# A change to a kernel

A Trainium2 kernel in Tile for eight cores. Each change is traced through the code before it is run; then its result is given, and at the end why.

## The inputs

From the reference program:

~~~python
D_MODEL = 1024
BATCH = 1
SEQ = 512
DEPTH = 2
GRID_W = 64
EPS = 1e-6
Q_BLOCK = 128
ROPE_THETA = 10000.0
NEG_INF = -1e30
N_GROUPS = 4
GROUP_WIDTH = D_MODEL // N_GROUPS
MIX_WIDTH = N_GROUPS * GROUP_WIDTH
D_FF = 256 * ((8 * D_MODEL // 3 + 255) // 256)
NA_HEAD_DIM = 64
NA_HEADS = GROUP_WIDTH // NA_HEAD_DIM
NA_KH = 8
NA_KW = 16
MLA_HEADS = 4
MLA_V = GROUP_WIDTH // MLA_HEADS
MLA_NOPE = 64
MLA_ROPE = 32
MLA_Q_RANK = D_MODEL // 4
MLA_KV_RANK = D_MODEL // 8
DIFF_HEADS = 4
DIFF_V = GROUP_WIDTH // DIFF_HEADS
DIFF_QK = DIFF_V // 2
GQA_HEADS = 4
GQA_KV_HEADS = 2
GQA_DIM = GROUP_WIDTH // GQA_HEADS
T5_BUCKETS = 32
T5_MAX_DIST = 128
A_IN = 3 * NA_HEADS * NA_HEAD_DIM
B_IN = MLA_Q_RANK + MLA_KV_RANK + MLA_ROPE
C_IN = 3 * DIFF_HEADS * DIFF_V
D_IN = (GQA_HEADS + 2 * GQA_KV_HEADS) * GQA_DIM
IN_WIDTH = A_IN + B_IN + C_IN + D_IN
IN_SPLITS = [A_IN, A_IN + B_IN, A_IN + B_IN + C_IN]
kernel_name = 'hybrid_parallel_heads_encoder'
~~~

The reference program's inputs, by name, type and shape, before any split over the cores:

~~~text
x: bfloat16 [1, 512, 1024]
ffn1_norm: bfloat16 [2, 1024]
ffn1_w_gate: bfloat16 [2, 1024, 2816]
ffn1_w_up: bfloat16 [2, 1024, 2816]
ffn1_w_down: bfloat16 [2, 2816, 1024]
mix_norm: bfloat16 [2, 1024]
w_in: bfloat16 [2, 1024, 2464]
na_q_norm: bfloat16 [2, 64]
na_k_norm: bfloat16 [2, 64]
na_rpb: bfloat16 [2, 4, 15, 31]
na_beta: bfloat16 [2, 256]
mla_q_lat_norm: bfloat16 [2, 256]
mla_w_uq: bfloat16 [2, 256, 384]
mla_kv_lat_norm: bfloat16 [2, 128]
mla_w_ukv: bfloat16 [2, 128, 512]
mla_q_norm: bfloat16 [2, 96]
mla_k_norm: bfloat16 [2, 96]
mla_beta: bfloat16 [2, 256]
diff_q_norm: bfloat16 [2, 32]
diff_k_norm: bfloat16 [2, 32]
diff_lambda: bfloat16 [2, 4, 32]
diff_subln: bfloat16 [2, 64]
gqa_q_norm: bfloat16 [2, 64]
gqa_k_norm: bfloat16 [2, 64]
gqa_beta: bfloat16 [2, 256]
w_out: bfloat16 [2, 1024, 1024]
ffn2_norm: bfloat16 [2, 1024]
ffn2_w_gate: bfloat16 [2, 1024, 2816]
ffn2_w_up: bfloat16 [2, 1024, 2816]
ffn2_w_down: bfloat16 [2, 2816, 1024]
final_norm: bfloat16 [2, 1024]
t5_bias: bfloat16 [32, 4]
~~~

## The kernel

This version passes the check below. Parts that the changes do not touch are left out, as marked.

~~~python
import math
from contextlib import ExitStack
import ml_dtypes
import numpy as np
import concourse.bass as bass
import concourse.tile as tile
from concourse import mybir
BF = mybir.dt.bfloat16
F32 = mybir.dt.float32
HF = mybir.dt.float16
AF = mybir.ActivationFunctionType
ALU = mybir.AluOpType
# ... lines 13 to 82 left out
    same = (p[:, None] % 32 == p[None] % 32).astype(np.float32)
# ... lines 84 to 93 left out
def kernel(tc: tile.TileContext, ins: dict, outs: list) -> None:
# ... lines 95 to 110 left out
    with es:
# ... lines 112 to 114 left out
        w1 = es.enter_context(tc.sbuf_pool(name="w1", bufs=1))
# ... lines 116 to 120 left out
        def behind(*engines):
            st = ExitStack()
            for e in engines:
                prev = next((i for i in reversed(nc.cur_bb.bb.instructions) if i.engine == e), None)
                if prev is not None:
                    st.enter_context(tc.issue_after(prev))
            return st
        PE, DVE, ACT, POOL = (
            mybir.EngineType.PE, mybir.EngineType.DVE, mybir.EngineType.Activation, mybir.EngineType.Pool,
# ... lines 130 to 207 left out
        idh = K.tile([128, 128], HF, name="idh")
# ... lines 209 to 221 left out
        G2 = w1.tile([64, 128], BF, name="grow2")
# ... lines 223 to 228 left out
        oh = w1.tile([32, 1024], BF, name="oh", tag="oh")
        t5 = w1.tile([32, 1], BF, name="t5")
        rm = w1.tile([128, 2, 2, 2, 32], F32, name="rm")
        rg = w1.tile([128, 2, 2, 2, 64], F32, name="rg", tag="rg")
        gm = w1.tile([128, 2, 2, DEPTH, 32], BF, name="gm")
        gg = w1.tile([128, 2, 2, DEPTH, 64], BF, name="gg")
        rp = w1.tile([128, DEPTH, 465], BF, name="rp")
        lp = w1.tile([128, DEPTH, 4, 32], BF, name="lp")
# ... lines 237 to 263 left out
        def rope_loads():
            ld(rg[:], c_gqa[bass.ds(pid, 1), :, :].rearrange("o p (h s i f) -> (o p) h s i f", h=2, s=2, i=2))
# ... lines 266 to 269 left out
                    nc.gpsimd.tensor_copy(sw(t, 1)[:, :, z, :], sw(t, 0)[:, :, 1 - z, :])
        def bias_loads():
            ld(fl[:], c_flags[bass.ds(pid, 1), :, :].rearrange("o b x -> (o b) x"))
            ld(oh[:], c_oh[bass.ds(pid, 1), :, :].rearrange("o b x -> (o b) x"))
            ld(rp[:], ins["na_rpb"].rearrange("l o a b -> o l (a b)").to_broadcast([128, DEPTH, 465]))
        def late_loads():
            ld(mk[:], c_mask[bass.ds(pid, 1), :, :, :].rearrange("o p q c -> (o p) q c"))
            ld(lp[:], ins["diff_lambda"][:, :, :].unsqueeze(0).to_broadcast([128, DEPTH, 4, 32]))
            for c in range(4):
                ld(
                    gf[32 * c : 32 * c + 32],
                    ins["final_norm"][:, 256 * c : 256 * c + 256].unsqueeze(0).to_broadcast([32, DEPTH, 256]),
                )
        def gc(name, l):
            o, n = {"ffn1": (8 * l, 8), "mix": (16 + 8 * l, 8), "ffn2": (32 + 8 * l, 8), "lat": (48 + 3 * l, 3),
                    "y0": (56 + 4 * l, 4), "y1": (64 + 4 * l, 4)}[name]
            return gcol[:, o : o + n]
        gx = K.tile([128, DEPTH, 2], F32, name="gx")
        nlam = K.tile([128, DEPTH], F32, name="nlam")
        B5 = K.tile([128, 2, 512], BF, name="B5")
        BN = [K.tile([128, 2, 512], BF, name=f"BN{l}") for l in range(DEPTH)]
        MTa = K.tile([128, DEPTH, 2, 2, 2, 32], HF, name="MT")
        GTa = K.tile([128, DEPTH, 2, 2, 2, 64], HF, name="GT")
        MT = [MTa[:, l] for l in range(DEPTH)]
        GT = [GTa[:, l] for l in range(DEPTH)]
        sT = [K.tile([128, 8, 96], HF, name=f"sT{h}") for h in range(2)]
        sM = K.tile([96, 8, 2, 48], HF, name="sM")
        pads = [w1.tile([128, 15, 128], BF, name=f"pad{l}", tag=f"pad{l}") for l in range(DEPTH)]
        frow = w1.tile([128, 1024], BF, name="frow", tag="frow")
        def setup_zero():
            for t in sT:
                nc.gpsimd.memset(t[64:128, :, 48:96], 0.0)
            for t in pads:
                nc.gpsimd.memset(t[:], 0.0)
        def setup_pads(l):
            if True:
                rv = rp[:, l, :].rearrange("p (a b) -> p a b", a=15)
                nc.vector.tensor_scalar(pads[l][:, :, 48:79], rv, fl[:, 0:1], None, op0=ALU.mult)
                lo = pads[l][:, :, 64:95]
                nc.vector.scalar_tensor_tensor(lo, rv, fl[:, 1:2], lo, op0=ALU.mult, op1=ALU.add)
        def setup_pads_pool(l):
            rv = rp[:, l, :].rearrange("p (a b) -> p a b", a=15)
            nc.gpsimd.tensor_scalar(pads[l][:, :, 48:79], rv, fl[:, 0:1], None, op0=ALU.mult)
            nc.gpsimd.tensor_scalar(rv, rv, fl[:, 1:2], None, op0=ALU.mult)
            lo = pads[l][:, :, 64:95]
            nc.gpsimd.tensor_tensor(lo, lo, rv, op=ALU.add)
        def setup_t5():
            t5r = raws["t5r"]
            for j in range(2):
                fp = psum(PM, [128, 512], F32, "m")
                nc.tensor.matmul(fp[:], t5r[:], oh[:, 512 * j : 512 * j + 512], start=True, stop=True)
                nc.scalar.copy(frow[:, 512 * j : 512 * j + 512], fp[:])
        def scratch_write(l):
            return ld(
                bass.AP(tensor=dna[l], offset=0, ap=[[16 * 3072 + 128, 8], [3073, 16], [1, 1920]]),
                pads[l][:].rearrange("p a b -> p (a b)"),
            )
        def scratch_t5():
            ld(bass.AP(tensor=d5, offset=0, ap=[[16 * 2048 + 64, 8], [2049, 16], [1, 1024]]), frow[:])
        raws = {}
        def scratch_read(l):
            raws[l] = w1.tile([128, 2, 512], BF, name=f"rawN{l}", tag=f"pad{l}")
            for qt in range(2):
                ld(
                    raws[l][:, qt].rearrange("p (r c) -> p r c", r=8),
                    bass.AP(tensor=dna[l], offset=7 * 128 + 63 - 32 * qt, ap=[[3072, 128], [128, 8], [1, 64]]),
                )
            if l == 0:
                raws["5"] = w1.tile([128, 2, 512], BF, name="raw5", tag="frow")
                ld(raws["5"][:], bass.AP(tensor=d5, offset=511, ap=[[2048, 128], [-32, 2], [1, 512]]))
        def setup_gains():
            gps = psum(PM, [128, 64], BF, "m")
            nc.tensor.transpose(gps[:], G2[:], ident[0:64, 0:64])
            nc.vector.tensor_copy(gcol[:, 16:80], gps[:])
            for i, r, p0, p1, s in (
                (0, 56, 0, 64, 8.0), (0, 56, 64, 128, 32**0.5), (1, 60, 0, 64, 96**0.5), (1, 60, 64, 128, 1.0),
            ):
                nc.vector.scalar_tensor_tensor(
                    gx[p0:p1, :, i], gcol[p0:p1, 16 + r : 18 + r], s, gcol[p0:p1, 18 + r : 20 + r], op0=ALU.mult, op1=ALU.mult
                )
# ... lines 350 to 360 stand in the diff
        def keys(t, qt, hf):
            return t[:, qt].rearrange("p (R h t a) -> p h t R a", h=2, t=2, a=16)[:, hf]
        def in_order(t, qt, hf):
            return t[:, qt, 256 * hf : 256 * hf + 256].rearrange("p (t R a) -> p t R a", t=2, R=8)
        def setup_na(l):
            for qt in range(2):
                for hf in range(2):
                    mv = mk[:, qt, 32 * hf : 32 * hf + 32].rearrange("p (t a) -> p t a", t=2)
                    nc.vector.tensor_tensor(
                        in_order(BN[l], qt, hf), keys(raws[l], qt, hf), mv.unsqueeze(2).to_broadcast([128, 2, 8, 16]), op=ALU.add
                    )
        def setup_b5():
            for qt in range(2):
                for hf in range(2):
                    nc.scalar.copy(in_order(B5, qt, hf), keys(raws["5"], qt, hf))
        def setup_lam():
            pr = w1.tile([128, DEPTH, 2, 32], F32, name="lpr")
            lv = lp[:].rearrange("p l (i j) f -> p l i j f", j=2)
            nc.vector.tensor_tensor(pr[:], lv[:, :, :, 0, :], lv[:, :, :, 1, :], op=ALU.mult)
            ls = w1.tile([128, DEPTH, 2], F32, name="ls")
            nc.vector.tensor_reduce(ls[:], pr[:], axis=AX.X, op=ALU.add)
            le = w1.tile([128, DEPTH, 2], F32, name="le")
            nc.scalar.activation(le[:], ls[:], AF.Exp)
            for l in range(DEPTH):
                li = 0.8 - 0.6 * math.exp(-0.3 * l)
                nc.vector.scalar_tensor_tensor(
                    nlam[:, l : l + 1], le[:, l, 1:2], -li, le[:, l, 0:1], op0=ALU.add, op1=ALU.subtract
                )
        def rsqrt(dst, src, n):
            nc.gpsimd.tensor_tensor(dst, src, mh[:, 0:n], op=ALU.pow)
        def rsqrt_act(dst, src, n):
            t = wk.tile([128, n], F32, name="lnv", tag=f"lnv{n}")
            nc.scalar.activation(t[:], src, AF.Ln)
            nc.scalar.activation(dst, t[:], AF.Exp, scale=-0.5)
        def act_set(name):
            tc.keep_in_program_order(nc.scalar.preload_act_table_set(name))
        wb = {}
        def warm(n):
            wp = wb["b"] if "b" in wb else psum(PM, [128, 128], F32, "m")
            for _ in range(n):
                nc.tensor.matmul(wp[:], idh[:], idh[:], start=True, stop=True)
        nst, r1, c1 = {}, {}, {}
        def n_sq(h, x=None, col=0, gain=None):
            x = xr[h][:] if x is None else x
            ss = wk.tile([128, 2], F32, name="ss", tag=f"ss{h}")
            sq = wk.tile([128, 256], F32, name="sq", tag="sq")
            nc.scalar.activation(sq[:], x, AF.Square, accum_out=ss[:, 0:1])
            nst[h] = dict(ss=ss, x=x)
            if gain is not None:
                xg = wk.tile([128, 256], F32, name="xg", tag=f"xg{h}", bufs=1)
                nc.vector.tensor_tensor(xg[:], x, gain, op=ALU.mult)
                sg = wk.tile([128, 256], F32, name="sgx", tag="sq")
                nc.scalar.activation(sg[:], xg[:], AF.Square, accum_out=ss[:, 1:2])
                nst[h]["xg"] = xg
        def n_mm(h, n=1):
            mp = psum(PM, [128, 2], F32, "m")
            nc.tensor.matmul(mp[:, 0:n], blk[:], nst[h]["ss"][:, 0:n], start=True, stop=True)
            return mp
        def n_ss(h):
            xg = nst[h].get("xg")
            mp = n_mm(h, 1 if xg is None else 2)
            v = wk.tile([128, 4], F32, name="v", tag="v")
            r = wk.tile([128, 2], F32, name="r", tag=f"r{h}")
            nc.vector.tensor_scalar(v[:, 0:1], mp[:, 0:1], EPS, None, op0=ALU.add)
            if xg is None:
                rsqrt(r[:, 0:1], v[:, 0:1], 1)
                nst[h]["r"] = r[:, 0:1]
            else:
                nc.vector.reciprocal(v[:, 2:3], v[:, 0:1])
                nc.vector.tensor_scalar(v[:, 1:2], mp[:, 1:2], v[:, 2:3], EPS, op0=ALU.mult, op1=ALU.add)
                rsqrt(r[:], v[:, 0:2], 2)
                rc = wk.tile([128, 1], F32, name="rc", tag=f"rc{h}")
                nc.vector.tensor_tensor(rc[:], r[:, 0:1], r[:, 1:2], op=ALU.mult)
                nst[h].update(x=xg[:], r=rc[:], rf=r[:, 0:1], r1=r[:, 1:2])
        def n_ss_act(h):
            mp = n_mm(h)
            lv = wk.tile([128, 1], F32, name="lnv", tag="lnv1")
            nc.scalar.activation(lv[:], mp[:, 0:1], AF.Ln, bias=cE[:, 4:5])
            r = wk.tile([128, 1], F32, name="r", tag=f"ra{h}")
            nc.scalar.activation(r[:], lv[:], AF.Exp, scale=-0.5)
            nst[h]["r"] = r[:]
        def n_xs(h, x=None, r=None):
            x = nst[h]["x"] if x is None else x
            r = nst[h]["r"] if r is None else r
            xs = wk.tile([128, 256], HF, name="xs", tag="xs")
            nc.vector.tensor_scalar(xs[:], x, r, None, op0=ALU.mult)
            nst[h]["xs"] = xs
        def n_tp(h, gains, out):
            tp = psum(PM, [128, 2, 128], HF, "m")
# ... lines 450 to 478 left out
        def ffn_ag(l, w, h):
            hT = wk.tile([128, 8, 32], HF, name=f"hT{h}", tag=f"hT{h}")
            n_xs(h)
            n_tp(h, gc(f"ffn{w}", l), hT[:])
            ag = wk.tile([128, 8, 8, 32], HF, name=f"ag{h}", tag=f"ag{h}", bufs=1)
            allgather(ag[:], hT[:], "R p k t -> S p R k t", f"s{h}")
            ags[h] = ag
            if w == 1:
                with behind(DVE):
                    n_keep(h)
        def ffn_gu(l, w, h, after={}):
            wg, wu, wd, _ = F[l, w]
            agv = ags[h][:].rearrange("p R k (t a) -> p k t R a", t=2)
            act = wk.tile([128, 3, 256], HF, name=f"act{h}", tag=f"act{h}", bufs=1)
# ... lines 493 to 509 left out
        def ffn_dn(l, w, h, after={}):
            wd, act = F[l, w][2], acts[h]
            recv = wk.tile([128, 2, 1024], HF, name=f"recv{h}", tag=f"recv{h}", bufs=1)
            pairs = []
            snds = [wk.tile([128, 1024], HF, name="snd", tag="snd", bufs=3) for _ in range(2)]
# ... lines 515 to 568 left out
        def mc_x(l, h):
            hT = wk.tile([128, 8, 32], HF, name=f"mT{h}", tag=f"hT{h}")
            n_tp(h, gc("mix", l), hT[:])
            hd = wk.tile([128, 8, 2, 2, 16], HF, name="hd", tag="hd")
# ... lines 573 to 622 left out
        def mc_latc(l, h):
            L = mx[h]["L"]
            lat = wk.tile([128, 3, 32], HF, name="lat", tag="lat")
            krd = wk.tile([32, 4, 32], HF, name="krd", tag="krd")
# ... lines 627 to 637 left out
        def mc_lT(l, h):
            lat, g = mx[h]["lat"], gc("lat", l)
            lT = wk.tile([128, 3, 32], HF, name="lT", tag="lT")
            nc.vector.tensor_tensor(lT[:], lat[:], g.unsqueeze(2).to_broadcast([128, 3, 32]), op=ALU.mult)
            lD = wk.tile([128, 2, 2, 16], HF, name="lD", tag="lD")
# ... lines 643 to 686 left out
        def mc_nn(h):
            nn = wk.tile([128, 12, 32], HF, name="nn", tag="nn")
# ... lines 689 to 693 left out
        def mc_g(l, h):
            ng = mx[h]["nn"][:, 4:8, :]
            g1 = wk.tile([128, 2, 64], HF, name="g1", tag="g1")
            g2 = wk.tile([128, 2, 64], HF, name="g2", tag="g2")
# ... lines 698 to 707 left out
        def mc_Tn(l, h):
            s4 = sT[h][:].rearrange("p (h e) f -> p h e f", e=2)
            fl_n = mx[h]["nn"][:].rearrange("p g d -> p (g d)")
            tn = psum(PM, [128, 2, 128], HF, "m")
# ... lines 712 to 716 left out
        def mc_Tg(l, h):
            s4 = sT[h][:].rearrange("p (h e) f -> p h e f", e=2)
            tg = psum(PM, [64, 2, 128], HF, "m")
# ... lines 720 to 723 left out
            rT = wk.tile([128, 8, 96], HF, name=f"rT{h}", tag=f"rT{h}", bufs=1)
# ... lines 725 to 745 left out
        def mc_sendV(l, h):
            V, rl = mx[h]["V"], mx[h]["rl"]
            sV = wk.tile([128, 2, 4, 64], HF, name="sV", tag="sV")
# ... lines 749 to 752 left out
            rV = wk.tile([128, 512], HF, name=f"rV{h}", tag=f"rV{h}", bufs=1)
# ... lines 754 to 764 left out
            sh["zr"] = wk.tile([128, 2, 2, 32], F32, name="zr", tag="zr", bufs=1)
            m1 = wk.tile([128, 2, 2, 32], F32, name="m1", tag="m1", bufs=1)
            m2 = wk.tile([128, 2, 2, 32], F32, name="m2", tag="m2", bufs=1)
            nc.gpsimd.tensor_tensor(m1[:], z4[:, :, :, 64:96], MT[l][:, :, 0], op=ALU.mult)
            for z in range(2):
                nc.gpsimd.tensor_tensor(
                    m2[:, :, :, 16 * z : 16 * z + 16], z4[:, :, :, 80 - 16 * z : 96 - 16 * z],
                    MT[l][:, :, 1, :, 16 * z : 16 * z + 16], op=ALU.mult,
                )
            nc.gpsimd.tensor_tensor(sh["zr"][:], m1[:], m2[:], op=ALU.add)
        def mc_mla0(l):
            sz, rl, av, ev = (sh[k] for k in ("sz", "rl", "av", "ev"))
            q = wk.tile([128, 2, 7], F32, name="szq", tag="szq")
            nc.vector.tensor_tensor(q[:, :, 0], rl[:, :, 1], sz[:, :, 3], op=ALU.mult)
            nc.vector.tensor_tensor(q[:, :, 1], q[:, :, 0], q[:, :, 0], op=ALU.mult)
            nc.vector.tensor_scalar(q[:, :, 5], av[:, :, 0], 96 * EPS, None, op0=ALU.mult)
            nc.vector.tensor_scalar(q[:, :, 6], ev[:, :, 3], 96 * EPS, None, op0=ALU.mult)
            sh["q"] = q
        def mc_mla1(l):
            sz, q = sh["sz"], sh["q"]
            nc.vector.tensor_tensor(q[:, :, 1], q[:, :, 1], sz[:, :, 1], op=ALU.mult)
            nc.vector.tensor_tensor(q[:, :, 6], q[:, :, 6], sz[:, :, 2], op=ALU.add)
            nc.vector.tensor_tensor(q[:, :, 3], q[:, :, 5], sz[:, :, 0], op=ALU.add)
            nc.vector.tensor_tensor(q[:, :, 4], q[:, :, 1], q[:, :, 6], op=ALU.add)
            t = wk.tile([128, 2, 2], F32, name="lnz", tag="lnz")
            rz = wk.tile([128, 2, 2], F32, name="rz", tag="rz")
            nc.scalar.activation(t[:], q[:, :, 3:5], AF.Ln)
            nc.scalar.activation(rz[:], t[:], AF.Exp, scale=-0.5)
            sh["rz"] = rz
        def mc_mla2(l):
            zs, zr, q, rz = (sh[k] for k in ("zs", "zr", "q", "rz"))
            rk = wk.tile([128, 2], F32, name="rk", tag="rk")
            mq = wk.tile([128, 2, 2, 96], HF, name="mq", tag="mq", bufs=1)
            nc.gpsimd.tensor_tensor(rk[:], rz[:, :, 1], q[:, :, 0], op=ALU.mult)
            nc.gpsimd.tensor_tensor(
                mq[:, :, :, 64:96], zr[:], rz[:].unsqueeze(3).to_broadcast([128, 2, 2, 32]), op=ALU.mult
            )
            nc.vector.tensor_tensor(
                mq[:, :, 0, 0:64], zs[:, :, 0:64], rz[:, :, 0:1].to_broadcast([128, 2, 64]), op=ALU.mult
            )
            mark["mla"] = nc.gpsimd.tensor_tensor(
                mq[:, :, 1, 0:64], zs[:, :, 96:160], rk[:].unsqueeze(2).to_broadcast([128, 2, 64]), op=ALU.mult
            )
            sh["mq"] = mq
        def mc_sendM(l):
            mq = sh["mq"]
            tm = psum(PM, [96, 2, 2, 128], HF, "m")
            for h in range(2):
                for i in range(2):
                    nc.tensor.transpose(tm[:, h, i, :], mq[:, h, i, :], idh[:])
            m5 = sM[:].rearrange("p (c e) h f -> p c e h f", e=2)
            for h in range(2):
                nc.vector.tensor_copy(m5[:, :, :, h, 0:32], hv(tm[:, h, 1, :]).unsqueeze(2).to_broadcast([96, 4, 2, 32]))
            for h in range(2):
                mark["sM"] = nc.scalar.activation(m5[:, :, :, h, 32:48], he(tm[:, h, 0, :]), AF.Copy, scale=gx[0:96, l, 1:2])
            rM = wk.tile([96, 8, 2, 48], HF, name="rM", tag="rM", bufs=1)
            alltoall([(rM[:].rearrange("p R h f -> p R (h f)"), sM[:].rearrange("p S h f -> p S (h f)"), COLS)], "m0")
            sh["rM"] = rM
        def queries_m(qt):
            Q, qcopy = sh["Q"]
            Q[qt]["m"] = qcopy(96, sh["rM"][:, :, qt, 32:48], "q_m")
        def attention(l):
            (TA, _, _), (TB, _, _) = rx[0], rx[1]
            def qcopy(p1, src, nm, eng=nc.gpsimd):
                q = wk.tile([128, 8, 16], HF, name=nm, tag=nm)
                eng.tensor_copy(q[0:p1], src)
                return q[:].rearrange("p R a -> p (R a)")
            yR = w1.tile([128, 2, 260], HF, name="yR")
            rx[0].append(yR)
            Q = [{}, {}]
            sh["Q"] = Q, qcopy
            def queries(qt, eng):
                Q[qt]["n"] = qcopy(128, rx[qt][0][:, :, 32:48], "q_nd", eng)
                Q[qt]["g"] = qcopy(64, rx[qt][0][0:64, :, 80:96], "q_g", eng)
            queries(0, nc.vector)
            sh["Q1"] = lambda: queries(1, nc.gpsimd)
            maps = [
                ("na", 0, 64, "n", (TA, TB), 0, BN[l], 0, 0),
                ("d0", 64, 96, "n", (TA, TB), 0, B5, 2, 1),
                ("d1", 96, 128, "n", (TA, TB), 0, B5, 2, 1),
# ... lines 845 to 851 stand in the diff
            for qt in range(2):
                state.append(
                    dict(
                        yp=yp2[:, qt], E={}, PT={},
                        ls=wk.tile([128, 8], F32, name="lsum", tag="lsum"),
                        nm=wk.tile([128, 8], F32, name="nmax", tag="nmax"),
                        il=wk.tile([128, 8], F32, name="il", tag="il"),
                    )
                )
            def scores(qt, i):
                nme, p0, p1, q, ks, kc, bias, g, vc = maps[i]
                t = state[qt]
                if nme == "ml":
                    ks = [sh["rM"][:, :, hf] for hf in range(2)]
                q = Q[qt][q]
                S = psum(PG, [128, 512], F32, "g")
                if (qt, i) == (0, 0):
                    for _ in range(12):
                        nc.tensor.matmul(S[:, 0:128], idh[:], idh[:], start=True, stop=True)
                if bias is not None:
                    nc.tensor.matmul(S[:], ident[:], bias[:, qt, :], start=True, stop=False)
                for hf in range(2):
                    kT = ks[hf][p0:p1, :, kc : kc + 32].rearrange("p R (t a) -> p t R a", t=2)
                    mm = nc.tensor.matmul(S[:, 256 * hf : 256 * hf + 256], q[p0:p1, :], kT, start=bias is None, stop=bias is None or hf == 1)
                t["S", i] = S
                if (qt, i) == (0, 0):
                    mark["s0"] = mm
            def maxi(qt, i):
                t = state[qt]
                nc.vector.tensor_reduce(t["nm"][:, i : i + 1], t["S", i][:], axis=AX.X, op=ALU.max, negate=True)
            def expo(qt, i):
                nme, t = maps[i][0], state[qt]
                S = t["S", i]
                Em = wk.tile([128, 512], HF, name="E", tag="E", bufs=5)
                nc.scalar.activation(Em[:], S[:], AF.Exp, bias=t["nm"][:, i : i + 1], accum_out=t["ls"][:, i : i + 1])
                t["E"][nme] = Em
            def inverse(qt, i):
                t = state[qt]
                nc.vector.reciprocal(t["il"][:, i : i + 1], t["ls"][:, i : i + 1])
            def weights(qt, i):
                if maps[i][0] == "d1":
                    t = state[qt]
                    rho = wk.tile([128, 2], F32, name="rho", tag="rho")
                    nc.vector.scalar_tensor_tensor(
                        rho[:, 1:2], t["ls"][:, 1:2], nlam[:, l : l + 1], t["il"][:, 2:3], op0=ALU.mult, op1=ALU.mult
                    )
                    t["rho"] = rho
            def diagonal(qt, i):
                if maps[i][0] == "d1":
                    t = state[qt]
                    t["dg"] = dg = wk.tile([128, 128], HF, name="dg", tag="dg")
                    nc.vector.tensor_scalar(dg[:], idh[:], t["rho"][:, 1:2], None, op0=ALU.mult)
            def transp(qt, i):
                nme = maps[i][0]
                t = state[qt]
                if nme == "d0":
                    return
                if nme == "d1":
                    tp = psum(PM, [128, 4, 128], F32, "m")
                    for kt in range(4):
                        nc.tensor.matmul(tp[:, kt, :], t["E"]["d0"][:, 128 * kt : 128 * kt + 128], idh[:], start=True, stop=False)
                        nc.tensor.matmul(tp[:, kt, :], t["E"]["d1"][:, 128 * kt : 128 * kt + 128], t["dg"][:], start=False, stop=True)
                else:
                    tp = psum(PM, [128, 4, 128], HF, "m")
                    for kt in range(4):
                        nc.tensor.transpose(tp[:, kt, :], t["E"][nme][:, 128 * kt : 128 * kt + 128], idh[:])
                PT = wk.tile([128, 4, 128], HF, name="PT", tag="PT", bufs=3)
                if nme == "na" or (qt, i) in ((0, 4), (1, 4)):
                    nc.vector.tensor_copy(PT[:], tp[:])
                else:
                    nc.scalar.copy(PT[:], tp[:])
                t["PT"][i] = PT
            def pv(qt, i):
                g, vc = maps[i][7:9]
                t = state[qt]
                if i not in t["PT"]:
                    return
                for kt in range(4):
                    o = 256 * (kt % 2) + 64 * vc
                    nc.tensor.matmul(
# ... lines 932 to 934 left out
                nc.vector.tensor_scalar(yS[:, qt, 64 * g : 64 * g + 64], t["yp"][:, g, :], t["il"][:, j : j + 1], None, op0=ALU.mult)
            def squares(qt, i):
# ... lines 937 to 940 left out
                yg = yS[:, qt, 64 * g : 64 * g + 64]
                nc.vector.scalar_tensor_tensor(
                    sq[:], yg, 1.0, yg, op0=ALU.mult, op1=ALU.mult, accum_out=sums(yS, qt)[:, g : g + 1]
                )
                if i == 4:
                    alltoall([(yR[:, qt, :], yS[:, qt, :], ROWS)], f"s{qt}")
# ... lines 947 to 961 left out
        def out_r(qt):
# ... lines 963 to 971 left out
            yn = wk.tile([128, 4, 64], HF, name="yn", tag="yn")
            nc.vector.tensor_tensor(yn[:], yR[:, qt, 0:256].rearrange("p (g d) -> p g d", g=4), yr[:].unsqueeze(2).to_broadcast([128, 4, 64]), op=ALU.mult)
            ym[qt] = yn
        def out_t(l, qt):
            yn = ym[qt]
            tp = psum(PM, [128, 2, 128], HF, "m")
            for gp in range(2):
                nc.tensor.transpose(tp[:, gp, :], yn[:, 2 * gp : 2 * gp + 2, :].rearrange("p g d -> p (g d)"), idh[:])
            yT = wk.tile([128, 2, 4, 32], HF, name="yT", tag="yT")
# ... lines 981 to 985 left out
        def out_p(l, h, M, after={}):
# ... lines 987 to 1000 left out
            o = wk.tile([128, 256], BF, name="of", tag="of")
# ... lines 1002 to 1009 left out
                d = (nc.sync if h == 0 or c % 2 else nc.scalar).dma_start(out=dst[h, c], in_=og[32 * c : 32 * c + 32, :, :])
                if h == 0:
                    st.append(d)
        es.enter_context(tc.manual_schedule(engines={PE, mybir.EngineType.SP}))
        LNEXP, SILU = "natural_log_exp_and_others", "silu_and_others"
        M = load_mix(0)
        for h in range(2):
            n_sq(h, x=xb[:, h, :])
        for h in range(2):
            n_ss(h)
        gps = psum(PM, [128, 16], BF, "m")
        nc.tensor.transpose(gps[:], grow[:], ident[0:16, 0:16])
        nc.vector.tensor_copy(gcol[:, 0:16], gps[:])
        warm(6)
        for h in range(2):
            ffn_ag(0, 1, h)
        warm(24)
        for h in range(2):
            nc.vector.tensor_copy(xr[h][:], xb[:, h, :])
        with behind(POOL):
            setup_zero()
        bias_loads()
        M[4](BLOCKS[:4], 3)
        ld(red[:], c_red[:])
        M[4](BLOCKS[4:], 3)
        rope_loads()
        ld(rm[:], c_mla[bass.ds(pid, 1), :, :].rearrange("o p (h s i f) -> (o p) h s i f", h=2, s=2, i=2))
        M[5]()
        for l in range(DEPTH):
            if l == 0:
                ffn_gu(l, 1, 0)
            else:
                with behind(DVE):
                    setup_na(1)
                gl = gf[:, l - 1, :]
                ffn_gu(l, 1, 0, {(1, 0): lambda: ffn_red(1, gl), (2, -1): lambda: n_ss(1)})
            ffn_dn(l, 1, 0, {"pre": lambda: ffn_ag(l, 1, 1)} if l else {})
            def setup_early():
                with behind(DVE):
                    if l == 0:
                        raws["t5r"] = t5r = w1.tile([32, 128], BF, name="t5r")
                        nc.vector.tensor_copy(t5r[:], t5[:].to_broadcast([32, 128]))
                    M[7]()
                if l == 0:
                    with behind(DVE, ACT, POOL):
                        setup_swaps()
                    with behind(DVE):
                        setup_pads(0)
            ffn_gu(l, 1, 1, {(2, 0): lambda: (mc_eps(0), setup_early()), (1, 0): lambda: (ffn_red(0), mc_xs(0)), (2, 1): lambda: mc_x(l, 0) if l else None})
            def setup_bias():
                if l == 0:
                    with behind(ACT, DVE):
                        setup_t5()
                    scratch_write(0)
                    scratch_t5()
                    late_loads()
                    scratch_read(0)
            def late_x():
                if l == 0:
                    setup_gains()
                    mc_x(l, 0)
            ffn_dn(l, 1, 1, {"pre": late_x, (0, 0): setup_bias})
            act_set(LNEXP)
            with tc.manual_schedule(engines={DVE, ACT, POOL}):
                mc_qk(l, 0, M)
                mc_sq(0)
                mc_lat(l, 0, M)
                mc_rr(0)
                mc_latc(l, 0)
                mc_epsV(0)
                ffn_red(1)
                mc_xs(1)
                mc_nn(0)
                mc_av(0)
                mc_l2(0)
                mc_v(l, 0, M, 0)
                mc_x(l, 1)
                mc_lT(l, 0)
                mc_eps(1)
                mc_Tn(l, 0)
# ... lines 1090 to 1098 stand in the diff
                mc_lat(l, 1, M)
                mc_smm(0)
                mc_v(l, 0, M, 1)
                mc_rr(1)
                mc_latc(l, 1)
                mc_av2(0)
                mc_nn(1)
                mc_l2(1)
                mc_rl(0)
                mc_up(l, 0, M)
                mc_zc(0)
                mc_vup(l, 0, M)
                mc_v(l, 1, M, 0)
                mc_Tn(l, 1)
                mc_g(l, 1)
                mc_lT(l, 1)
                mc_Tg(l, 1)
# ... lines 1116 to 1121 stand in the diff
                mc_epsV(1)
                mc_smm(1)
                mc_up(l, 1, M)
                mc_av(1)
                mc_av2(1)
                mc_zq(0)
                mc_zc(1)
                mc_v(l, 1, M, 1)
                mc_rl(1)
                mc_zq(1)
                att = attention(l)
                next(att)
                mc_sendV(l, 0)
                mc_vup(l, 1, M)
                if l == 0:
                    next(att)
                    mc_sendV(l, 1)
                    mc_zr(l)
                    mc_mla0(l)
                else:
                    mc_sendV(l, 1)
                    mc_zr(l)
                    mc_mla0(l)
                    next(att)
                mc_mla1(l)
                next(att)
                mc_mla2(l)
                sh["Q1"]()
                next(att)
                mc_sendM(l)
                next(att)
                for qt in range(2):
                    queries_m(qt)
                if l == 0:
                    setup_pads_pool(1)
                for n in att:
                    pass
            if l == 0:
                gate.append(mark["send"])
                M[6]((0, 1, 2))
                gate.append(mark["s0"])
                M[6]((3,))
                F[0, 2] = load_ffn(0, 2)
                gate.append(mark["sM"])
                F[0, 2][3]()
                scratch_write(1)
                scratch_read(1)
                F[1, 1] = load_ffn(1, 1)
                F[1, 1][3]((0,))
            else:
                gate.append(mark["red"])
                M[6]()
                gate.append(mark["sM"])
                F[1, 2] = load_ffn(1, 2)
                F[1, 2][3]()
            warm(4)
            out_r(0)
            warm(14)
            out_t(l, 0)
            warm(4)
            out_p(l, 0, M, {3: lambda: out_r(1)})
            warm(14)
            n_ss_act(0)
            warm(4)
            out_t(l, 1)
            act_set(SILU)
            out_p(l, 1, M, {1: lambda: ffn_ag(l, 2, 0)})
            warm(24)
            del wb["b"]
# ... lines 1191 to 1196 stand in the diff
                M[5]()
                M[4](BLOCKS[:4], 1)
                M[4](BLOCKS[4:], 2)
            ffn_dn(l, 2, 0)
            ffn_gu(l, 2, 1, {(1, 0): lambda: ffn_red(0, None if last else gf[:, l, :]), (2, 0) if last else (2, -1): lambda: n_ss(0)})
            if not last:
                ffn_dn(l, 2, 1, {"pre": lambda: ffn_ag(l + 1, 1, 0)})
            else:
                ffn_dn(l, 2, 1, {(0, 0): lambda: final(l, 0)})
                act_set(LNEXP)
                tc.add_manual_dep(st[0].ins, mark["tail"].ins.name, SYNC, reason="stores stay out of the exchange's way")
                ffn_red(1)
                fx = wk.tile([128, 256], F32, name="fx", tag="xg1", bufs=1)
                nc.vector.tensor_tensor(fx[:], xr[1][:], gf[:, l, :], op=ALU.mult)
                nst[1]["fx"] = fx
                n_ss_act(1)
                final(l, 1)
~~~

## The check

Each version is built for the chip and then run in the instruction-level simulator with its race detector on. The run must end, and the outputs must be finite and agree with the reference within bounds. A version can fail by a data race, a semaphore race, a deadlock, NaN or inf, wrong values, a read of memory that it has not written, or a refusal by the build. The simulator fills memory that was never written with NaN and refuses most reads of bytes that still belong to an earlier tile. Tile gives a tile its slot at its first write; tiles of one tag take their slots in the order in which the code first writes them, while other ready work may be reordered; a deadlock over slots is found when the kernel is built.

## Change 1, to the kernel above

~~~diff
--- before.py
+++ after.py
@@ -350,11 +350,11 @@
             for l in range(DEPTH):
                 y1 = gc("y1", l)[0:64]
                 nc.vector.tensor_scalar(y1, y1, 0.2 + 0.6 * math.exp(-0.3 * l), None, op0=ALU.mult)
-        def setup_ropes(which, a, b):
+        def setup_ropes(which, a, b, eng=nc.vector):
             for i in range(2):
                 for cs in range(2):
                     for tab, gn, rt, w in (((MTa, gm, rm, 32), (GTa, gg, rg, 64))[which],):
-                        nc.vector.tensor_tensor(
+                        eng.tensor_tensor(
                             tab[:, a:b, :, cs, i, :], rt[:, :, cs, i, :].unsqueeze(1).to_broadcast([128, b - a, 2, w]),
                             gn[:, cs, i, a:b].unsqueeze(2).to_broadcast([128, b - a, 2, w]), op=ALU.mult,
                         )
@@ -845,7 +845,7 @@
                 ("gq", 0, 64, "g", (TA, TB), 48, None, 3, 2),
                 ("ml", 0, 96, "m", None, 0, None, 1, 3),
             ]
-            yS = w1.tile([128, 2, 260], HF, name="yS", tag="rg")
+            yS = w1.tile([128, 2, 260], HF, name="yS", tag="frow")
             state = []
             yp2 = psum(PD, [128, 2, 4, 64], F32, "d")
             wb["b"] = psum(PD, [128, 128], F32, "d")
@@ -1090,9 +1090,6 @@
                 if l == 0:
                     setup_ropes(1, 0, 1)
                 mc_g(l, 0)
-                if l == 0:
-                    setup_ropes(0, 0, 2)
-                    setup_ropes(1, 1, 2)
                 mc_qk(l, 1, M)
                 mc_Tg(l, 0)
                 mc_sq(1)
@@ -1116,6 +1113,7 @@
                 if l == 0:
                     nc.gpsimd.tensor_copy(redb[:], red[:, 0, :])
                     nc.gpsimd.tensor_scalar(id64[:], ident[:], 1.0 / 64, None, op0=ALU.mult)
+                    setup_ropes(0, 0, 1, nc.gpsimd)
                     setup_b5()
                     setup_na(0)
                     setup_lam()
@@ -1191,6 +1189,9 @@
             ffn_gu(l, 2, 0, {(0, 1): lambda: n_ss(1), (1, 0): lambda: ffn_ag(l, 2, 1)})
             last = l + 1 == DEPTH
             if not last:
+                with behind(DVE):
+                    setup_ropes(0, 1, 2)
+                    setup_ropes(1, 1, 2)
                 gate.append(mark["gu", 0])
                 F[1, 1][3]((1,))
                 M = load_mix(1)
~~~

### Trace

1. The hunks in order.
 - `setup_ropes` gains `eng=nc.vector`. It reads `gm`/`rm` or `gg`/`rg` and writes `MTa` or `GTa`.
 - `yS` moves from tag `"rg"` to tag `"frow"` in pool `w1` (`bufs=1`).
 - `setup_ropes(0, 0, 2)` and `setup_ropes(1, 1, 2)` leave the place after `mc_g(l, 0)`.
 - `setup_ropes(0, 0, 1, nc.gpsimd)` is added after the `id64` line.
 - `setup_ropes(0, 1, 2)` and `setup_ropes(1, 1, 2)` are added on Vector after `ffn_gu(l, 2, 0, ...)`, in layer 0 only.

2. Coverage of the tables. Before, `MTa` layers 0 and 1 were filled by one call, and `GTa` layers 0 and 1 by two. Now `GTa[:, 0]` comes from the kept `setup_ropes(1, 0, 1)`, `MTa[:, 0]` from the Pool call, and `MTa[:, 1]` and `GTa[:, 1]` from the tail calls. Every (i, cs) pair is still visited by the two loops, so all four parts are written once.

3. Is any part read before its new writer? `MT[l]` is read in the printed lines that build `sh["zr"]`, `z4[:, :, :, 64:96], MT[l][:, :, 0]`, on Pool. The only call that fits is `mc_zr(l)`, which stands after `next(att)` and so after the Pool call in program order. For layer 0 the data is therefore there, and Tile tracks the dependence through the tile. The body of `mc_g` is partly left out. Its table by shape is `GT[l]`, 64 wide, and `GT[0]` is written just above `mc_g(l, 0)`. Layer 1 readers run in the next trip of `for l in range(DEPTH)`, traced after the tail calls of trip 0. No printed line reads `MTa` or `GTa` whole.

4. Operands of the Pool call, with a=0, b=1, w=32. The output is `MTa[:, 0:1, :, cs, i, :]`, [128, 1, 2, 32] fp16. The first input is `rm[:, :, cs, i, :]`, [128, 2, 32], given a dim of 1. The second is `gm[:, cs, i, 0:1]`, [128, 1, 32], broadcast to [128, 1, 2, 32]. The shapes agree. All three are in SBUF, so the Trainium skill's ban on Pool touching PSUM is not met. Mixed dtypes with a zero-step operand are computed in fp32 on the ordinary elementwise path of that engine. `mc_mla2` already issues a Pool `tensor_tensor` with three free dims, a broadcast and an fp16 output. Nothing in the operands is refused on the printed evidence.

5. Pool neighbours. Ahead of the call stand the copies into `redb` and `id64`. Its inputs come from `ld(rm[:], ...)`, issued before the layer loop, and from `gm`, whose swapped halves `setup_swaps` writes on Pool during the first `ffn_gu(l, 1, 1, ...)`. Could consecutive Pool instructions read stale bytes from another core's partitions? Here the `tensor_copy` and `tensor_tensor` calls keep each core on its own 16 partitions, and Tile adds the waits. The in-order Pool stream holds nothing here that waits on a later instruction.

6. Slot of tag `"frow"`. The first writes in order are `frow` (`setup_t5`), `raw5` (`scratch_read(0)`), `yS` of layer 0 and `yS` of layer 1. `frow` is freed after the `scratch_t5` DMA. `raw5` is read only by `setup_b5`, which is called before `attention(l)` in the manually ordered ACT stream. `yS` of layer 0 is first written inside the attention generator, by `nc.vector.tensor_scalar(yS[:, qt, ...`. So its wait on four ACT copies is for earlier work and forms no cycle. `yS` of layer 1 waits for the layer 0 sends `alltoall([(yR[:, qt, :], yS[:, qt, :], ROWS)]`, the same relation it had under the old tag. Sizes: `frow` and `raw5` are 2048 bytes per partition and `yS` is 2·260·2 = 1040, so the slot does not grow.

7. Slot of tag `"rg"`. `rg` must now live until the tail of layer 0. Had `yS` kept that tag, its first write would have waited on a read traced after attention. The retag removes that cycle. No other printed tile uses `"rg"`; whether a left-out line does cannot be seen. `gm`, `gg` and `rm` have slots of their own and no printed later writer.

8. The tail calls. `with behind(DVE)` puts a NoSync edge from the latest Vector instruction, an earlier one. The eight instructions have SBUF inputs starting at partition 0, which closes the different-quadrant hang. They need only `rm`, `rg`, `gm` and `gg`, all long ready. They stand before `gate.append(mark["gu", 0])`, and that mark is set in the earlier `ffn_gu`.

9. Weighing. Values are unchanged, each table part keeps a writer before its reader, and both tags order without a cycle. The riskiest new access is the write of `yS` into the slot of `raw5`. It is closed by `setup_b5()` standing before `att = attention(l)`. The forecast is a pass, the remaining doubt being left-out users of the two tags.

Verdict before the run: it passes the check (chance of passing: 88 in 100).

### Result

The version passed the check.

## Why change 1 passed

A near version deadlocked:

~~~text
concourse.bass_interp.DeadlockException: Deadlock detected!
Tile yS_1110 (needed by I-1290, InstTensorScalarPtr from kernel.py::935) is waiting for a slot of tag 'rg' of pool 'w1' (bufs=1); all of that tag's slots are held by rg_165.
If the tiles on a line above must be live at the same time, raise bufs= for their tag or give some of them another tag.
Core 0, ins I-1292, InstTensorScalarPtr from kernel.py::895 deadlocked waiting for instruction I-1290, InstTensorScalarPtr from kernel.py::935 to start in instruction I-1292
[cut]
~~~

From that version to this one:

~~~diff
--- before.py
+++ after.py
@@ -846,5 +846,5 @@
                 ("ml", 0, 96, "m", None, 0, None, 1, 3),
             ]
-            yS = w1.tile([128, 2, 260], HF, name="yS", tag="rg")
+            yS = w1.tile([128, 2, 260], HF, name="yS", tag="frow")
             state = []
             yp2 = psum(PD, [128, 2, 4, 64], F32, "d")
@@ -1155,7 +1155,4 @@
                 for n in att:
                     pass
-                if l == 0:
-                    setup_ropes(0, 1, 2)
-                    setup_ropes(1, 1, 2)
             if l == 0:
                 gate.append(mark["send"])
@@ -1193,4 +1190,7 @@
             last = l + 1 == DEPTH
             if not last:
+                with behind(DVE):
+                    setup_ropes(0, 1, 2)
+                    setup_ropes(1, 1, 2)
                 gate.append(mark["gu", 0])
                 F[1, 1][3]((1,))
~~~

The easiest place to break is the slot of `rg`. `setup_ropes(1, 1, 2)` reads `rg`, and it now runs after attention. In `w1`, with `bufs=1`, a tile of the same tag first written while `rg` still has a later reader must wait for that reader.

In the near version `yS` carried `tag="rg"`, and the two layer 1 `setup_ropes` calls followed `for n in att`. The message says I-1290, the first write of `yS`, waits for a slot held by `rg_165`. Both lie under `tc.manual_schedule(engines={DVE, ACT, POOL})`, so Vector had to write `yS` before it could reach the read that frees `rg`. I-1292, waiting for I-1290 to start, is likely the next Vector work behind it.

`yS = w1.tile([128, 2, 260], HF, name="yS", tag="frow")` cuts this. That slot's earlier tiles are `frow`, last read by `scratch_t5`, and `raw5`, last read by `setup_b5()`, both ahead of `attention(l)`. Moving the calls to `with behind(DVE)` still leaves them after the write, so by the slot rule the move alone would not have freed `rg`; neither half was run alone.

In the starting kernel the tag was safe because every `setup_ropes` call stood before `attention(l)`. That a slot is taken at first write is stated with the check; that it stays held while its tile still has an access to come is shown by the message.

On a chip. No chip run of this version is shown, and a pass in the simulator leaves that open.

The trace in hindsight. The forecast was right. Steps 6 and 7 decided it: the old tag would have made `yS` wait on "a read traced after attention", and the new one waits only on the four ACT copies of `setup_b5`. 

Step 3 rested on the partly left-out bodies of `mc_zr` and `mc_g`, step 5 on that of `setup_swaps`, and step 8 on the unprinted place where `mark["gu", 0]` is set. The pass settles, for the simulator, the doubt about unseen users of the two tags and about the late writers of layer 1's tables.

To carry over. When a reader of a single-buffered tile is moved later, find every tile sharing its tag that is first written after that tile, and check that none of those first writes precedes the reader on an engine kept in program order or is work that the reader has to follow. When a tile is retagged, check that the last reads of the new slot's earlier tiles come before its first write.
